# A change to a kernel

A Trainium2 kernel in Tile for eight cores. Each change is traced through the code before it is run; then its result is given, and at the end why.

## The inputs

From the reference program:

~~~python
D_MODEL = 1024
BATCH = 1
SEQ = 512
DEPTH = 2
GRID_W = 64
Q_BLOCK = 128
HEAD_DIM = 64
EPS = 1e-6
A_HEADS = 8
A_KV_HEADS = 2
A_GROUP = A_HEADS // A_KV_HEADS
A_WIDTH = A_HEADS * HEAD_DIM
A_KV_WIDTH = A_KV_HEADS * HEAD_DIM
ROPE_THETA = 10000.0
B_WIDTH = D_MODEL // 2
B_GROUPS = 8
CONV_WIDTH = 31
EVEN_IN = A_WIDTH + 2 * A_KV_WIDTH + 2 * B_WIDTH
EVEN_MIX = A_WIDTH + B_WIDTH
C_HEADS = 8
C_HEAD_DIM = D_MODEL // (2 * C_HEADS)
C_WIDTH = 2 * C_HEADS * C_HEAD_DIM
ODD_IN = 3 * C_WIDTH
REL_BUCKETS = 32
REL_MAX_DIST = 128
MOE_GROUPS = 4
MOE_PER_GROUP = 8
MOE_EXPERTS = MOE_GROUPS * MOE_PER_GROUP
MOE_TOPK = 2
MOE_HIDDEN = 512
MOE_BLOCK = 128
N_EVEN = (DEPTH + 1) // 2
N_ODD = DEPTH // 2
kernel_name = 'hybrid_gqa_conformer_diffattn_hmoe_encoder'
~~~

The reference program's inputs, by name, type and shape, before any split over the cores:

~~~text
x: bfloat16 [1, 512, 1024]
norm_mix: bfloat16 [2, 1024]
norm_ffn: bfloat16 [2, 1024]
norm_final: bfloat16 [1024]
ev_w_in: bfloat16 [1, 1024, 1792]
ev_q_norm: bfloat16 [1, 64]
ev_k_norm: bfloat16 [1, 64]
ev_conv_w: bfloat16 [1, 31, 512]
ev_conv_b: bfloat16 [1, 512]
ev_gn_g: bfloat16 [1, 512]
ev_gn_b: bfloat16 [1, 512]
ev_w_out: bfloat16 [1, 1024, 1024]
od_w_in: bfloat16 [1, 1024, 3072]
od_lam_q1: bfloat16 [1, 64]
od_lam_k1: bfloat16 [1, 64]
od_lam_q2: bfloat16 [1, 64]
od_lam_k2: bfloat16 [1, 64]
od_subln: bfloat16 [1, 128]
od_w_out: bfloat16 [1, 1024, 1024]
rel_bias: bfloat16 [32, 8]
moe_w_group: bfloat16 [2, 1024, 4]
moe_b_group: bfloat16 [2, 4]
moe_w_expert: bfloat16 [2, 1024, 32]
moe_b_expert: bfloat16 [2, 32]
moe_w1: bfloat16 [2, 32, 1024, 512]
moe_w3: bfloat16 [2, 32, 1024, 512]
moe_w2: bfloat16 [2, 32, 512, 1024]
~~~

## The kernel

This version passes the check below. Parts that the changes do not touch are left out, as marked.

~~~python
import math
import numpy as np
import concourse.bass as bass
from concourse import mybir
F32 = mybir.dt.float32
BF = mybir.dt.bfloat16
I32 = mybir.dt.int32
ALU = mybir.AluOpType
ACT = mybir.ActivationFunctionType
AX = mybir.AxisListType
ET = mybir.EngineType
GROUPS = [list(range(8))]
LAM_INIT = 0.8 - 0.6 * math.exp(-0.3)
def input_shard_spec():
    a8 = ("core_a", "core_b", "hbm")
    return {
        "rel_bias": (None, a8),
        "ev_conv_w": (None, None, a8),
        "ev_conv_b": (None, a8),
        "ev_gn_g": (None, a8),
        "ev_gn_b": (None, a8),
    }
def _bucket(rel):
    nb, max_exact = 16, 8
    ret = np.where(rel > 0, nb, 0)
    n = np.abs(rel)
    nf = np.maximum(n, 1).astype(np.float32)
    large = max_exact + (
        np.log(nf / np.float32(max_exact)) / np.float32(math.log(128 / max_exact)) * np.float32(nb - max_exact)
    ).astype(np.int32)
    large = np.minimum(large, nb - 1)
    return ret + np.where(n < max_exact, n, large)
def _constants():
# ... lines 34 to 44 left out
    cf[:, 256:288] = np.tile(64.0 * np.arange(4) + 1, 8)[None, :]
    cf[:, 288:352] = (p[:, None] % 64 == np.arange(64)[None, :]) - 1.0 / 64
    cf[:, 352:368] = np.tile(64 + 128.0 * np.arange(4), 4)[None, :]
# ... lines 48 to 65 left out
def kernel(tc, ins, outs):
    import ml_dtypes
    nc = tc.nc
    ins = {k: v[tuple(slice(None) for _ in v.shape)] for k, v in ins.items()}
    pin = [False]
    class Ordered:
        def __init__(self, eng):
            self.eng = eng
        def __getattr__(self, name):
            f = getattr(self.eng, name)
            if not pin[0] or not callable(f):
                return f
            def call(*a, **k):
                r = f(*a, **k)
                if isinstance(r, bass.BassInstruction):
                    tc.keep_in_program_order(r)
                return r
            return call
    V, S, T, P, D = (Ordered(e) for e in (nc.vector, nc.scalar, nc.tensor, nc.gpsimd, nc.sync))
# ... lines 85 to 90 left out
    bvec_d = nc.dram_tensor("bvec_scratch", [1, 1024], BF)
# ... lines 92 to 94 left out
    with contextlib.ExitStack() as es:
        cpool = es.enter_context(tc.tile_pool(name="consts", bufs=1))
        wpool = es.enter_context(tc.tile_pool(name="weights", bufs=1))
        sp = es.enter_context(tc.tile_pool(name="work", bufs=1))
        sm = es.enter_context(tc.tile_pool(name="small", bufs=1))
        s2p = es.enter_context(tc.tile_pool(name="mid", bufs=2))
        psp = es.enter_context(tc.psum_pool(name="ps", bufs=8))
        def ps(dt=F32):
            return psp.tile([128, 512 if dt == F32 else 1024], dt, tag="ps", name="ps")
        pin[0] = True
        rowa = cpool.tile([8, 128], BF, name="rowa")
        P.dma_start(out=rowa[:], in_=ins["norm_mix"][0:1].rearrange("l (k p) -> (l k) p", p=128))
        rowq = sp.tile([1, 128], BF, name="rowq")
        P.dma_start(out=rowq[:, 0:64], in_=ins["ev_q_norm"])
        P.dma_start(out=rowq[:, 64:128], in_=ins["ev_k_norm"])
        cB = cpool.tile([128, 896], BF, name="cB")
        D.dma_start(out=cB[:], in_=cb_d[:, :])
        win = ins["ev_w_in"][0].rearrange("(k p) n -> p k n", p=128)
        wz = wpool.tile([128, 8, 384], BF, tag="wz", name="wz")
        kvh = pid_sp // 4
        x = ins["x"]
        xf = sp.tile([128, 4, 1024], BF, tag="bigA", name="xf")
# ... lines 117 to 122 left out
        rope = sp.tile([128, 2, 4, 64], F32, tag="f1", name="rope")
        D.dma_start(out=rope[:].rearrange("p a c d -> p (a c d)"), in_=rope_d[:, :])
        cF = cpool.tile([128, 536], F32, name="cF")
# ... lines 126 to 128 left out
        rows = cpool.tile([36, 128], BF, name="rows")
        V.memset(rows[:], 0.0)
        cw2 = cpool.tile([16, 128], BF, name="cw2")
        V.memset(cw2[:], 0.0)
        rowp = sp.tile([1, 72], BF, name="rowp")
        rown = sp.tile([1, 1024], BF, tag="hT", name="rown")
        lamv = cpool.tile([1, 4, 64], BF, name="lamv")
        rbc = cpool.tile([32, 1], BF, name="rbc")
        ohs = sp.tile([32, 1024], BF, tag="oneT", name="ohs")
        wrb = sp.tile([128, 2, 8, 36], BF, tag="xb", name="wrb")
        P.dma_start(out=cw2[0:16, 0:64], in_=ins["ev_conv_w"][0, 0:31:2, :])
        P.dma_start(out=cw2[0:15, 64:128], in_=ins["ev_conv_w"][0, 1:31:2, :])
        P.dma_start(out=rows[33:34, 64:128], in_=ins["ev_gn_g"])
        P.dma_start(out=rows[34:35, 64:128], in_=ins["ev_gn_b"])
        P.dma_start(out=rows[35:36, 64:128], in_=ins["ev_conv_b"])
# ... lines 144 to 157 left out
        xown = sp.tile([128, 512], BF, name="xown")
        for dh in range(2):
            D.dma_start(out=xown[dh * 64:(dh + 1) * 64, :],
                        in_=x[0, bass.ds(pid_sp * 64, 64), dh * 512:(dh + 1) * 512])
        pin[0] = False
        def after(inst, *deps):
            for d in deps:
                tc.add_manual_dep(inst.ins, d.ins.name,
                                  mybir.DependencyInfo(mybir.DependencyClass.Sync, mybir.DependencyReason.DATA),
                                  reason="dma window")
        def load(which, gate=()):
            for f in which:
                after(f(), *gate)
        def moe_tiles():
            return (wpool.tile([128, 4, 8, 512], BF, tag="w1", name="w1"),
                    wpool.tile([128, 4, 8, 512], BF, tag="w3", name="w3"),
                    wpool.tile([128, 4, 4, 1024], BF, tag="w2", name="w2"))
        def moe_loads(l, tiles):
            res = []
            for t, n in zip(tiles, ("moe_w1", "moe_w3", "moe_w2")):
                res.append([
                    (lambda t=t, n=n, g=g: D.dma_start(
                        out=t[:, g],
                        in_=ins[n][l, bass.ds(pid_sp + g * 8, 1)].rearrange("o (k p) n -> p (o k) n", p=128)))
                    for g in range(4)])
            return res
        wout = wpool.tile([128, 8, 1024], BF, tag="wout", name="wout")
        wo = ins["ev_w_out"][0].rearrange("(s r p) n -> s p r n", s=2, p=64)
        moe_w = moe_tiles()
# ... lines 187 to 189 left out
        identB = cB[:, 0:128]
        identF = cF[:, 0:128]
        flip = [0]
        def evac(out, in_, scale=None):
            flip[0] ^= 1
            if flip[0]:
                if scale is None:
                    V.tensor_copy(out, in_)
                else:
                    V.tensor_scalar(out, in_, scale, None, ALU.mult)
            else:
                if scale is None:
                    S.copy(out, in_)
                else:
                    S.activation(out, in_, ACT.Copy, scale=scale)
        def rsq(ap):
            n = ap.free_size()
            mh = cF[:, 528:528 + n]
            if len(ap.shape) == 3:
                mh = mh.rearrange("p (a b) -> p a b", a=ap.shape[1])
            P.tensor_tensor(ap, ap, mh, ALU.pow)
        def rstd_of(xt):
            junk = sm.tile([128, 512], BF, name="junk")
            ss = sm.tile([128, 1], F32, name="ss")
            S.activation(junk[:], xt, ACT.Square, accum_out=ss[:])
            pq = ps()
            T.matmul(pq[:, 0:1], lhsT=cF[:, 128:256], rhs=ss[:], start=True, stop=True)
            r = sm.tile([128, 1], F32, name="rstd")
            V.tensor_scalar(r[:], pq[:, 0:1], 1e-6, None, ALU.add)
            rsq(r[:])
            return r
        def normalise(pn, pes, smes, ch):
            rse = s2p.tile([128, 1], F32, name="rse")
            V.reciprocal(rse[:], smes[ch][:])
            V.tensor_scalar(pn[:, ch, :], pes[ch][:], rse[:], None, ALU.mult)
        def transpose_p(pT, pn, kcs):
            for kc in kcs:
                px = ps(BF)
                for ch in range(4):
                    T.transpose(px[:, ch * 128:(ch + 1) * 128], pn[:, ch, kc * 128:(kc + 1) * 128], identB)
                evac(pT[:, kc, :], px[:, 0:512])
        def exchange(dst, src, **kw):
            with tc.collective(replica_groups=GROUPS, shared_outs=[dst], sems=1) as cc:
                (r,) = cc.sems
                n = cc.remote_dma_broadcast_einops(dst, src, remote_sem=r, **kw)
                cc.wait_inc(r, 16, acquire=[dst])
        def out_proj(mix, wt, xres, name, hook):
            po = ps()
            for r in range(8):
                for dh in range(2):
                    mm = T.matmul(po[dh * 64:(dh + 1) * 64, :], lhsT=mix[:, r, :],
                                  rhs=wt[:, r, dh * 512:(dh + 1) * 512], start=(r == 0), stop=(r == 7))
                    if r == 0 and dh == 0:
                        hook(mm)
            xo = sp.tile([128, 512], F32, tag=name, name=name)
            V.tensor_tensor(xo[:], po[:], xres, ALU.add)
            return xo
        def moe(l, x1, weights, name, hook):
            w1, w3, w2 = weights
            px = ps()
            for c in range(4):
                T.transpose(px[:, c * 128:(c + 1) * 128], x1[:, c * 128:(c + 1) * 128], identF)
            r = rstd_of(x1[:])
            xT = sp.tile([128, 4, 2, 2, 64], F32, tag="f2", name="xT")
            pxv = px[:].rearrange("p (c h t) -> p c h t", c=4, h=2)
            V.tensor_copy(xT[:, :, :, 0, :], pxv)
            S.copy(xT[:, :, :, 1, :], pxv)
            msg = sp.tile([128, 512], BF, tag="msg", name="msg")
            V.tensor_scalar(msg[:], x1[:], r[:], None, ALU.mult)
# ... lines 259 to 263 left out
            lg = sm.tile([128, 36], F32, name="lg")
            V.scalar_tensor_tensor(lg[:], plg[:, 0:36], r[:], gbc[:, l * 36:l * 36 + 36], ALU.mult, ALU.add)
            gm = sm.tile([128, 1], F32, name="gm")
            V.reduce_max(gm[:], lg[:, 0:4], axis=AX.X)
            oh = sm.tile([128, 4], F32, name="oh")
            V.tensor_scalar(oh[:], lg[:, 0:4], gm[:], 1.0, ALU.is_ge, ALU.subtract)
            em = sm.tile([128, 32], F32, name="em")
# ... lines 271 to 273 left out
            m8 = sm.tile([128, 8], F32, name="m8")
            V.max(m8[:], em[:])
            nm = sm.tile([128, 2], F32, name="nm")
            V.tensor_scalar(nm[:, 0:1], m8[:, 0:1], -1.0, None, ALU.mult)
            V.tensor_scalar(nm[:, 1:2], gm[:], -1.0, None, ALU.mult)
            ee = sm.tile([128, 32], F32, name="ee")
            S.activation(ee[:], em[:], ACT.Exp, bias=nm[:, 0:1])
            ge = sm.tile([128, 4], F32, name="ge")
            gs = sm.tile([128, 1], F32, name="gs")
            S.activation(ge[:], lg[:, 0:4], ACT.Exp, bias=nm[:, 1:2], accum_out=gs[:])
            ex = sm.tile([128, 32], F32, name="ex")
            den = sm.tile([128, 1], F32, name="den")
            V.scalar_tensor_tensor(ex[:], em[:], m8[:, 1:2], ee[:], ALU.is_ge, ALU.mult, accum_out=den[:])
            dg = sm.tile([128, 1], F32, name="dg")
            V.tensor_tensor(dg[:], den[:], gs[:], ALU.mult)
            rd = sm.tile([128, 1], F32, name="rd")
            V.reciprocal(rd[:], dg[:])
            gmsg = sm.tile([128, 32], BF, name="gmsg")
            V.tensor_scalar(gmsg[:], ex[:], rd[:], None, ALU.mult)
            ev = sp.tile([128, 8, 512], BF, tag="bigB", name="ev")
            gev = sm.tile([128, 8, 32], BF, name="gev")
# ... lines 295 to 297 left out
                cc.remote_dma_broadcast_einops(gev[:], gmsg[:], remote_sem=rb, repeat="R p f -> S p R f")
                cc.wait_inc(rb, 16, acquire=[gev[:]])
                cc.wait_inc(ra, 16, acquire=[ev[:]])
            gl = sm.tile([128, 8, 4], F32, name="gl")
            hk = V.tensor_copy(gl[:], gev[:].rearrange("p r (g i) -> p r g i", g=4)[:, :, :, bass.ds(pid_v, 1)]
                          .rearrange("p r g o -> p r (g o)"))
            hook(hk)
            M = sm.tile([128, 9, 4], BF, name="M")
            V.memset(M[:, 8, :], 0.0)
            V.tensor_scalar(M[:, 0:8, :], gl[:], 0.0, None, ALU.is_gt)
            gt = sm.tile([128, 8], BF, name="gt")
            with nc.allow_low_precision(reason="one nonzero term"):
                V.reduce_sum(gt[:], gl[:], axis=AX.X)
            pp = ps()
            pv = pp[:, 0:36].rearrange("p (r e) -> p r e", e=4)
# ... lines 313 to 317 left out
            rk = sm.tile([128, 9, 4], F32, name="rk")
            V.tensor_copy(rk[:], pv)
            t1 = sm.tile([128, 8, 4], F32, name="t1")
            V.scalar_tensor_tensor(t1[:], rk[:, 0:8, :], 64.0, M[:, 0:8, :], ALU.is_lt, ALU.mult)
            t2 = sm.tile([128, 8, 4], F32, name="t2")
            V.tensor_tensor(t2[:], rk[:, 0:8, :], cF[:, 256:288].rearrange("p (r e) -> p r e", e=4), ALU.add)
            t3 = sm.tile([128, 8, 4], F32, name="t3")
            V.tensor_tensor(t3[:], t1[:], t2[:], ALU.mult)
            slot = sm.tile([128, 8], F32, name="slot")
            V.reduce_sum(slot[:], t3[:], axis=AX.X)
            oneh = sp.tile([128, 8, 256], BF, tag="oneh", name="oneh")
            for R in range(8):
                V.tensor_scalar(oneh[:, R, :], cB[:, 256:512], slot[:, R:R + 1], None, ALU.is_equal)
            nr4 = sm.tile([128, 4, 4], F32, name="nr4")
            V.tensor_tensor(nr4[:], rk[:, 8, :].unsqueeze(2).to_broadcast([128, 4, 4]),
                            cF[:, 352:368].rearrange("p (e k) -> p e k", e=4), ALU.is_gt)
            nr = sm.tile([128, 4], F32, name="nr")
            V.reduce_sum(nr[:], nr4[:], axis=AX.X)
            cum = sm.tile([128, 5], F32, name="cum")
# ... lines 337 to 339 left out
            bs = sm.tile([128, 4], F32, name="bs")
            V.tensor_scalar(bs[:], cum[:, 0:4], 128.0, -63.0, ALU.mult, ALU.add)
            o1 = sm.tile([128, 8, 4], F32, name="o1")
            V.scalar_tensor_tensor(o1[:], rk[:, 0:8, :], 64.0, M[:, 0:8, :], ALU.is_ge, ALU.mult)
            o2 = sm.tile([128, 8, 4], F32, name="o2")
            V.tensor_tensor(o2[:], rk[:, 0:8, :], bs[:].unsqueeze(1).to_broadcast([128, 8, 4]), ALU.add)
            V.tensor_tensor(o2[:], o2[:], o1[:], ALU.mult)
            ovs = sm.tile([128, 8], F32, name="ovs")
            V.reduce_sum(ovs[:], o2[:], axis=AX.X)
            ej = sm.tile([1, 8, 4], F32, name="ej")
            V.tensor_tensor(ej[:], cum[0:1, 1:5].unsqueeze(1).to_broadcast([1, 8, 4]),
                            cF[0:1, 368:400].rearrange("p (j e) -> p j e", e=4), ALU.is_le)
            ejs = sm.tile([1, 9], F32, name="ejs")
            V.reduce_sum(ejs[:, 0:8], ej[:], axis=AX.X)
            V.tensor_copy(ejs[:, 8:9], cum[0:1, 4:5])
            eji = sm.tile([1, 9], I32, name="eji")
            V.tensor_copy(eji[:], ejs[:])
            def gather(oh_t, n, xg):
                for c in range(4):
                    pgs = [ps(), ps()]
                    for R in range(8):
                        for dh in range(2):
                            h = slice(dh * 64, dh * 64 + 64)
                            T.matmul(pgs[dh][:, 0:n], lhsT=ev[h, R, c * 128:(c + 1) * 128], rhs=oh_t[h, R, :],
                                     start=(R == 0), stop=(R == 7))
                    for dh in range(2):
                        k = dh * 4 + c
                        evac(xg[:, k, :], pgs[dh][:, 0:n], scale=cols[:, 16 + l * 8 + k:17 + l * 8 + k])
            xg = sp.tile([128, 8, 256], BF, tag="xg", name="xg")
            gather(oneh, 256, xg)
            oneT = sp.tile([128, 2, 512], BF, tag="oneT", name="oneT")
            gsl = sm.tile([128, 2], F32, name="gsl")
# ... lines 372 to 381 left out
            def act_pair(hT, p1, p3, n):
                for o in range(0, n, 256):
                    q = slice(o, o + 256)
                    th = s2p.tile([128, 256], F32, tag="pe0", name="th")
                    S.activation(th[:], p1[:, q], ACT.Tanh, scale=0.5)
                    sg = s2p.tile([128, 256], F32, tag="pe1", name="sg")
                    V.scalar_tensor_tensor(sg[:], th[:], 1.0, p1[:, q], ALU.add, ALU.mult)
                    V.scalar_tensor_tensor(hT[:, q], sg[:], 0.5, p3[:, q], ALU.mult, ALU.mult)
            hT = sp.tile([128, 4, 4, 64], BF, tag="hT", name="hT")
# ... lines 391 to 399 left out
            ysl = sp.tile([128, 2, 1024], BF, tag="ysl", name="ysl")
            for pr_ in range(2):
                for dh in range(2):
                    py = ps()
                    for m in range(4):
                        for q in range(2):
                            T.matmul(py[q * 64:(q + 1) * 64, :], lhsT=hT[:, pr_ * 2 + q, m, :],
                                     rhs=w2[:, pr_ * 2 + q, m, dh * 512:(dh + 1) * 512],
                                     start=(m == 0), stop=(m == 3))
                    evac(ysl[:, pr_, dh * 512:(dh + 1) * 512], py[:], scale=gsl[:, pr_:pr_ + 1])
            ysrc = sp.tile([128, 8, 512], BF, tag="bigA", name="ysrc")
            for s in range(8):
                pc_ = ps()
                for sc in range(2):
                    for dh in range(2):
                        T.matmul(pc_[dh * 64:(dh + 1) * 64, :], lhsT=oneT[:, sc, s * 64:(s + 1) * 64],
                                 rhs=ysl[:, sc, dh * 512:(dh + 1) * 512], start=(sc == 0), stop=(sc == 1))
                evac(ysrc[:, s, :], pc_[:])
            nrv = nc.values_load(eji[0:1, 8:9], min_val=0, max_val=8,
                                 skip_runtime_bounds_check_because="a core has at most 512 tokens over 4 experts")
            with tc.For_i(0, nrv, 1) as j:
                ee_ = nc.values_load(eji[0:1, bass.ds(j, 1)], engines=(ET.PE,), min_val=0, max_val=3,
                                     skip_runtime_bounds_check_because="expert index of a counted round")
                oho = sp.tile([128, 8, 128], BF, tag="oneh", name="oho")
                for R in range(8):
                    V.tensor_scalar(oho[:, R, :], cB[:, 256:384], ovs[:, R:R + 1], None, ALU.is_equal)
                V.tensor_scalar(ovs[:], ovs[:], -128.0, None, ALU.add)
                xo = sp.tile([128, 8, 128], BF, tag="xg", name="xo")
                gather(oho, 128, xo)
                ooT = sp.tile([128, 512], BF, tag="oneT", name="ooT")
# ... lines 430 to 436 left out
                gso = sm.tile([128, 1], F32, name="gso")
# ... lines 438 to 445 left out
                ho = sp.tile([128, 4, 128], BF, tag="hT", name="ho")
                act_pair(ho[:].rearrange("p m s -> p (m s)"), pht[0][:], pht[1][:], 512)
                yo = sp.tile([128, 1024], BF, tag="ysl", name="yo")
# ... lines 449 to 461 left out
            yrec = sp.tile([128, 8, 512], BF, tag="bigB", name="yrec")
# ... lines 463 to 466 left out
            x2 = sp.tile([128, 512], F32, tag=name, name=name)
            V.tensor_tensor(x2[:], psu[:], x1[:], ALU.add)
            return x2
        pin[0] = True
        pa = ps(BF)
        T.transpose(pa[:, 0:8], rowa[:], identB[0:8, 0:8])
        colA = cpool.tile([128, 8], F32, name="colA")
        V.tensor_copy(colA[:], pa[:, 0:8])
        pr = ps()
        T.matmul(pr[:, 0:128], lhsT=cB[0:1, 640:768], rhs=rowq[:], start=True, stop=True)
        gqk = cpool.tile([128, 128], F32, name="gqk")
        V.tensor_copy(gqk[:], pr[:, 0:128])
        wlo = sp.tile([128, 8, 128], BF, tag="xg", name="wlo")
        whi = sp.tile([128, 8, 320], BF, tag="oneh", name="whi")
        for k in range(8):
            S.activation(whi[:, k, 0:128], wz[:, k, 0:128], ACT.Copy, scale=colA[:, k:k + 1])
            V.scalar_tensor_tensor(wlo[:, k, :], wz[:, k, 0:128], colA[:, k:k + 1], whi[:, k, 0:128],
                                   ALU.mult, ALU.subtract)
        hT0 = sp.tile([128, 8, 512], BF, tag="bigB", name="hT0")
        for k in range(8):
            px = ps(BF)
            for ch in range(4):
                T.transpose(px[:, ch * 128:(ch + 1) * 128], xf[:, ch, k * 128:(k + 1) * 128], identB)
            if k % 3 == 2:
                S.copy(hT0[:, k, :], px[:, 0:512])
            else:
                V.tensor_copy(hT0[:, k, :], px[:, 0:512])
        V.tensor_tensor(whi[:, :, 128:192], wz[:, :, 128:192], colA[:].unsqueeze(2).to_broadcast([128, 8, 64]),
                        ALU.mult)
        rg = cpool.tile([128, 4, 2, 64], F32, tag="rg", name="rg")
        rs = cpool.tile([128, 4, 2, 64], F32, name="rs")
        for i in range(2):
            gi = gqk[:, i * 64:(i + 1) * 64]
            P.tensor_tensor(rg[:, :, i, :], rope[:, 0], gi.unsqueeze(1).to_broadcast([128, 4, 64]), ALU.mult)
            g4 = gi.rearrange("p (h s j) -> p h s j", h=2, s=2)
            r4 = rope[:, 1].rearrange("p c (h s j) -> p c h s j", h=2, s=2)
            o4 = rs[:, :, i, :].rearrange("p c (h s j) -> p c h s j", h=2, s=2)
            for s in range(2):
                for h in range(2):
                    P.tensor_tensor(o4[:, :, h, s, :], r4[:, :, h, s, :],
                                    g4[:, h, 1 - s, :].unsqueeze(1).to_broadcast([128, 4, 16]), ALU.mult)
        ss4 = sm.tile([128, 4], F32, name="ss4")
        junk4 = sp.tile([128, 1024], BF, tag="ysl", name="junk4")
        for ch in range(4):
            S.activation(junk4[:], xf[:, ch, :], ACT.Square, accum_out=ss4[:, ch:ch + 1])
        pzs = [ps(), ps()]
        for ch in range(4):
            pz, c = pzs[ch // 2], ch % 2
            for k in range(8):
                T.matmul(pz[:, c * 192:(c + 1) * 192], lhsT=hT0[:, k, ch * 128:(ch + 1) * 128],
                         rhs=whi[:, k, 0:192], start=(k == 0), stop=False)
                T.matmul(pz[:, c * 192:c * 192 + 128], lhsT=hT0[:, k, ch * 128:(ch + 1) * 128],
                         rhs=wlo[:, k, :], start=False, stop=(k == 7))
        V.tensor_tensor(whi[:, :, 192:320], wz[:, :, 192:320], colA[:].unsqueeze(2).to_broadcast([128, 8, 128]),
                        ALU.mult)
        pag = ps()
        for k in range(8):
            T.matmul(pag[:], lhsT=whi[:, k, 192:320], rhs=hT0[:, k, :], start=(k == 0), stop=(k == 7))
        rs4 = sm.tile([128, 4], F32, name="rs4")
        V.tensor_scalar(rs4[:], ss4[:], 1.0 / 1024, 1e-6, ALU.mult, ALU.add)
        ep4 = sm.tile([128, 4], F32, name="ep4")
        V.tensor_scalar(ep4[:], rs4[:], 1e-6, None, ALU.mult)
        rsq(rs4[:])
        prx = ps()
        for ch in range(4):
            T.matmul(prx[:, ch * 128:(ch + 1) * 128], lhsT=rs4[:, ch:ch + 1].to_broadcast([128, 128]), rhs=identF,
                     start=True, stop=True)
        mixs = sp.tile([128, 512], BF, tag="mixs", name="mixs")
        hp = sp.tile([128, 544], BF, name="hp")
        P.memset(hp[:], 0.0)
        qk = sp.tile([128, 4, 5, 64], BF, tag="ysl", name="qk")
        vt = sp.tile([128, 4, 64], BF, name="vt")
        zs = [pz[:, 0:384].rearrange("p (c a d) -> p c a d", c=2, a=3) for pz in pzs]
        st = []
        def rope_a(g):
            z, c0 = zs[g], g * 2
            sq = sm.tile([128, 2, 2, 64], F32, tag="sq%d" % g, name="sq")
            S.activation(sq[:], z[:, :, 0:2, :], ACT.Square)
            s2 = sm.tile([128, 2, 2], F32, tag="s2%d" % g, name="s2")
            V.reduce_sum(s2[:], sq[:], axis=AX.X)
            rq = sm.tile([128, 2, 2], F32, tag="rq%d" % g, name="rq")
            V.scalar_tensor_tensor(rq[:], s2[:], 1.0 / 64, ep4[:, c0:c0 + 2].unsqueeze(2).to_broadcast([128, 2, 2]),
                                   ALU.mult, ALU.add)
            rsq(rq[:])
            st.append((sq, rq))
        def rope_b(g):
            z, c0 = zs[g], g * 2
            ta = sm.tile([128, 2, 2, 64], F32, tag="ta%d" % g, name="ta")
            V.tensor_tensor(ta[:], z[:, :, 0:2, :], rg[:, c0:c0 + 2], ALU.mult)
            tb = st[g][0]
            for c in range(2):
                zz = z[:, c, 0:2, :].rearrange("p a (h s j) -> p (a h) s j", h=2, s=2)
                sv = rs[:, c0 + c].rearrange("p a (h s j) -> p (a h) s j", h=2, s=2)
                tv = tb[:, c].rearrange("p a (h s j) -> p (a h) s j", h=2, s=2)
                for s in range(2):
                    V.tensor_tensor(tv[:, :, s, :], zz[:, :, 1 - s, :], sv[:, :, s, :], ALU.mult)
            V.tensor_tensor(ta[:], ta[:], tb[:], ALU.add)
            return ta
        def rope_c(g, ta):
            c0 = g * 2
            V.tensor_tensor(ta[:], ta[:], st[g][1][:].unsqueeze(3).to_broadcast([128, 2, 2, 64]), ALU.mult)
            for (o, i) in ((0, 0), (2, 1)):
                S.copy(qk[:, c0:c0 + 2, o, :], ta[:, :, i, :])
            V.tensor_tensor(qk[:, c0:c0 + 2, 1:5:3, :], ta[:], qk[:, c0:c0 + 2, 0:3:2, :], ALU.subtract)
            S.copy(qk[:, c0:c0 + 2, 3, :], ta[:, :, 1, :])
        def vcopy(g):
            for c in range(2):
                S.activation(vt[:, g * 2 + c, :], zs[g][:, c, 2, :], ACT.Copy, scale=rs4[:, g * 2 + c:g * 2 + c + 1])
        qT = sp.tile([128, 3, 512], BF, tag="qkT", name="qT")
        def qk_transpose(g):
            for a in (1, 0, 2):
                m = 128 if a < 2 else 64
                px = ps(BF)
                for c in range(2):
                    T.transpose(px[0:m, c * 128:(c + 1) * 128],
                                qk[:, g * 2 + c, 2 * a:min(2 * a + 2, 5), :].rearrange("p a d -> p (a d)"), identB)
                (S.copy if a == 1 else V.tensor_copy)(qT[0:m, a, g * 256:(g + 1) * 256], px[0:m, 0:256])
        rope_a(0)
        t0_ = rope_b(0)
        rope_a(1)
        rope_c(0, t0_)
        t1_ = rope_b(1)
        vcopy(0)
        agc = sp.tile([128, 512], F32, tag="f3", name="agc")
        S.copy(agc[:], pag[:])
        rx = sp.tile([128, 512], F32, tag="f2", name="rx")
        S.copy(rx[:], prx[:])
        P.tensor_tensor(agc[:], agc[:], rx[:], ALU.mult)
        qk_transpose(0)
        rope_c(1, t1_)
        qk_transpose(1)
        thg = sp.tile([64, 512], F32, tag="f1", name="thg")
        S.activation(thg[:], agc[64:128, :], ACT.Tanh, scale=0.5)
        vcopy(1)
        pt = ps(BF)
        T.transpose(pt[:, 0:36], rows[:], identB[0:36, 0:36])
        T.transpose(pt[:, 64:80], cw2[:], identB[0:16, 0:16])
        pT = sp.tile([128, 4, 512], BF, tag="xg", name="pT")
        pn = sp.tile([128, 4, 512], BF, tag="oneh", name="pn")
        pSs = []
        for ch in range(4):
            pS = ps()
            T.matmul(pS[:], lhsT=qT[:, 0, ch * 128:(ch + 1) * 128], rhs=qT[:, 1, :], start=True, stop=False)
            T.matmul(pS[:], lhsT=qT[0:64, 0, ch * 128:(ch + 1) * 128], rhs=qT[0:64, 2, :], start=False, stop=True)
            pSs.append(pS)
        cols = cpool.tile([128, 36], F32, name="cols")
        V.tensor_copy(cols[:], pt[:, 0:36])
        wcol = cpool.tile([128, 16], F32, name="wcol")
        V.tensor_scalar(wcol[:], pt[:, 64:80], 0.5, None, ALU.mult)
        convw = cpool.tile([128, 16, 64], BF, tag="cw", name="convw")
        P.tensor_tensor(convw[:], cF[:, 288:352].unsqueeze(1).to_broadcast([128, 16, 64]),
                        wcol[:].unsqueeze(2).to_broadcast([128, 16, 64]), ALU.mult)
        gnh = cpool.tile([128, 2], F32, name="gnh")
        V.tensor_scalar(gnh[:], cols[:, 33:35], 0.5, None, ALU.mult)
        pc = ps()
        T.matmul(pc[64:128, 0:1], lhsT=cF[64:128, 288:352], rhs=cols[64:128, 35:36], start=True, stop=True)
        cbc = cpool.tile([128, 1], F32, name="cbc")
        V.tensor_copy(cbc[64:128, :], pc[64:128, 0:1])
        V.scalar_tensor_tensor(hp[0:64, 15:527], thg[:], 1.0, agc[0:64, :], ALU.add, ALU.mult)
        P.tensor_copy(hp[64:128, 14:526], hp[0:64, 15:527])
        H = slice(64, 128)
        pcv = ps()
        for j in range(16):
            T.matmul(pcv[H, :], lhsT=convw[:, j, :], rhs=hp[:, 2 * j:2 * j + 512], start=(j == 0), stop=(j == 15))
        pes, smes = [], []
        for ch in range(4):
            mx = s2p.tile([128, 1], F32, name="mx")
            V.reduce_max(mx[:], pSs[ch][:], axis=AX.X)
            nmx = s2p.tile([128, 1], F32, name="nmx")
            V.tensor_scalar(nmx[:], mx[:], -0.125, None, ALU.mult)
            pe = s2p.tile([128, 512], BF, tag="pe0", name="pe")
            sme = s2p.tile([128, 1], F32, name="sme")
            S.activation(pe[:], pSs[ch][:], ACT.Exp, bias=nmx[:], scale=0.125, accum_out=sme[:])
            pes.append(pe)
            smes.append(sme)
            if ch:
                normalise(pn, pes, smes, ch - 1)
        normalise(pn, pes, smes, 3)
        hc = sp.tile([128, 512], F32, tag="f2", name="hc")
        S.activation(hc[H, :], pcv[H, :], ACT.Identity, bias=cbc[H, :])
        sqc = sp.tile([128, 512], BF, tag="sqc", name="sqc")
        S.activation(sqc[H, :], pcv[H, :], ACT.Square, bias=cbc[H, :])
        transpose_p(pT, pn, range(0, 2))
        pvr = ps()
        for ch in range(4):
            T.matmul(pvr[:, ch:ch + 1], lhsT=sqc[H, ch * 128:(ch + 1) * 128], rhs=cB[H, 768:769], start=True, stop=True)
        rcv = sm.tile([128, 4], F32, name="rcv")
# ... lines 654 to 660 left out
        for ch in range(4):
            T.matmul(prb[H, ch * 128:(ch + 1) * 128], lhsT=rcv[:, ch:ch + 1].to_broadcast([128, 64]), rhs=identF,
                     start=True, stop=True)
        rv = sp.tile([128, 512], F32, tag="f3", name="rv")
        V.scalar_tensor_tensor(hc[H, :], hc[H, :], gnh[H, 0:1], prb[H, :], ALU.mult, ALU.mult)
        S.activation(rv[H, :], hc[H, :], ACT.Tanh, bias=gnh[H, 1:2])
        V.tensor_scalar(hc[H, :], hc[H, :], gnh[H, 1:2], None, ALU.add)
        S.copy(mixs[0:64, :], po[0:64, :])
        V.scalar_tensor_tensor(mixs[H, :], rv[H, :], 1.0, hc[H, :], ALU.add, ALU.mult)
        pin[0] = False
        gbc = cpool.tile([128, 72], F32, name="gbc")
        pr2 = ps()
        T.matmul(pr2[:, 0:72], lhsT=cB[0:1, 640:768], rhs=rowp[:], start=True, stop=True)
        V.tensor_copy(gbc[:], pr2[:, 0:72])
        wr = cpool.tile([128, 2, 8, 36], F32, name="wr")
        for l in range(2):
            P.tensor_tensor(wr[:, l], wrb[:, l],
                            cols[:, 16 + l * 8:24 + l * 8].unsqueeze(2).to_broadcast([128, 8, 36]), ALU.mult)
        bv = sp.tile([1, 1024], BF, tag="qkT", name="bv")
        for i in range(2):
            pb = ps()
            T.matmul(pb[0:1, :], lhsT=rbc[:], rhs=ohs[:, i * 512:(i + 1) * 512], start=True, stop=True)
            S.copy(bv[:, i * 512:(i + 1) * 512], pb[0:1, :])
        P.dma_start(out=bvec_d[:, :], in_=bv[:])
        lp = sm.tile([1, 2, 64], F32, name="lp")
        V.tensor_tensor(lp[:], lamv[:, 0:4:2, :], lamv[:, 1:4:2, :], ALU.mult)
        ls = sm.tile([1, 2], F32, name="ls")
        V.reduce_sum(ls[:], lp[:], axis=AX.X)
        le = sm.tile([1, 2], F32, name="le")
        S.activation(le[:], ls[:], ACT.Exp)
        nl = sm.tile([1, 1], F32, name="nl")
        V.scalar_tensor_tensor(nl[:], le[:, 1:2], -LAM_INIT, le[:, 0:1], ALU.add, ALU.subtract)
        pl = ps()
        T.matmul(pl[:, 0:1], lhsT=cF[0:1, 400:528], rhs=nl[:], start=True, stop=True)
        nlam = cpool.tile([128, 1], F32, name="nlam")
        V.tensor_copy(nlam[:], pl[:, 0:1])
        gfin = cpool.tile([128, 512], F32, tag="rg", name="gfin")
        pg = ps()
        for dh in range(2):
            T.matmul(pg[dh * 64:(dh + 1) * 64, :], lhsT=cB[0:1, 640:704],
                     rhs=rown[:, dh * 512:512 + dh * 512], start=True, stop=True)
        S.copy(gfin[:], pg[:])
        toep = cpool.tile([128, 896], BF, tag="cw", name="toep")
        bsrc = bvec_d[:, :]
        P.dma_start(out=toep[:], in_=bass.AP(bsrc.tensor, 0, [[1, 128], [1, 896]]))
        mix = sp.tile([128, 8, 64], BF, tag="mix", name="mix")
        exchange(mix[:], mixs[:].rearrange("p (s t) -> p s t", s=8), rearrange="R p S t -> S p R t")
        def w1hook(mm):
            load([l1_[3], l3_[3], l2_[0]], gate=(mm,))
        def w2hook(mm):
            load([l2_[1], l2_[2], l2_[3]]
                 + [lambda i=i: D.dma_start(out=wod[:, :, i * 128:(i + 1) * 128],
                                            in_=wodd[:, :, bass.ds(pid_sp * 128 + i * 1024, 128)]) for i in range(3)]
                 + [lambda: D.dma_start(out=wout1[:], in_=ins["od_w_out"][0].rearrange("(r p) n -> p r n", p=128))],
                 gate=(mm,))
        x1 = out_proj(mix, wout, xown[:], "x1", w1hook)
        wod = wpool.tile([128, 8, 384], BF, tag="wz", name="wod")
        wodd = ins["od_w_in"][0].rearrange("(k p) n -> p k n", p=128)
        wout1 = wpool.tile([128, 8, 1024], BF, tag="wout", name="wout1")
        x2 = moe(0, x1, moe_w, "x2", w2hook)
        moe_w1 = moe_tiles()
        m1_, m3_, m2_ = moe_loads(1, moe_w1)
        r = rstd_of(x2[:])
        xb = sp.tile([128, 512], BF, tag="xb", name="xb")
        V.tensor_scalar(xb[:], x2[:], r[:], None, ALU.mult)
        px = ps(BF)
        for c in range(4):
            T.transpose(px[:, c * 128:(c + 1) * 128], xb[:, c * 128:(c + 1) * 128], identB)
        hsrc = sp.tile([128, 4, 2, 64], BF, name="hsrc")
        V.tensor_tensor(hsrc[:], px[:, 0:512].rearrange("p (c h t) -> p c h t", c=4, h=2),
                        cols[:, 8:16].rearrange("p (h c) -> p c h", h=2).unsqueeze(3).to_broadcast([128, 4, 2, 64]),
                        ALU.mult)
        hall = sp.tile([128, 8, 512], BF, tag="bigA", name="hall")
        exchange(hall[:], hsrc[:].rearrange("p c h t -> p (c h t)"), repeat="R p f -> S p R f")
        h5 = hall[:].rearrange("p r (k t) -> p r k t", k=8)
        def wk(k, i):
            c, dh = k // 2, k % 2
            return wod[:, dh * 4 + c, i * 128:(i + 1) * 128]
        qkT = sp.tile([128, 2, 512], BF, tag="qkT", name="qkT")
# ... lines 740 to 747 left out
        vd = sp.tile([128, 4, 128], BF, name="vd")
# ... lines 749 to 755 left out
        pT = sp.tile([128, 4, 512], BF, tag="xg", name="pT1")
        pn = sp.tile([128, 4, 512], BF, tag="oneh", name="pn1")
        for ch in range(4):
            pes, rss = [], []
            pSs = [ps(), ps()]
            for c in range(2):
                h = slice(c * 64, c * 64 + 64)
                T.matmul(pSs[c][:], lhsT=qkT[h, 0, ch * 128:(ch + 1) * 128], rhs=qkT[h, 1, :], start=True, stop=False)
            for c in range(2):
                T.matmul(pSs[c][:], lhsT=cB[:, 128:256], rhs=toep[:, 384 - 128 * ch:896 - 128 * ch],
                         start=False, stop=True)
            for c in range(2):
                mx = s2p.tile([128, 1], F32, name="mx")
                V.reduce_max(mx[:], pSs[c][:], axis=AX.X)
                nmx = s2p.tile([128, 1], F32, name="nmx")
                V.tensor_scalar(nmx[:], mx[:], -0.125, None, ALU.mult)
                pe = s2p.tile([128, 512], BF, tag="pe%d" % c, name="pe")
                sme = s2p.tile([128, 1], F32, tag="sme%d" % c, name="sme")
                S.activation(pe[:], pSs[c][:], ACT.Exp, bias=nmx[:], scale=0.125, accum_out=sme[:])
                rse = s2p.tile([128, 1], F32, tag="rse%d" % c, name="rse")
                V.reciprocal(rse[:], sme[:])
                if c == 1:
                    V.tensor_tensor(rse[:], rse[:], nlam[:], ALU.mult)
                pes.append(pe)
                rss.append(rse)
            p2 = s2p.tile([128, 512], BF, name="p2")
            V.tensor_scalar(p2[:], pes[1][:], rss[1][:], None, ALU.mult)
            V.scalar_tensor_tensor(pn[:, ch, :], pes[0][:], rss[0][:], p2[:], ALU.mult, ALU.add)
        transpose_p(pT, pn, range(4))
        poo = ps()
        for ch in range(4):
# ... lines 787 to 789 left out
        sqo = sp.tile([128, 4, 128], F32, tag="f3", name="sqo")
        S.activation(sqo[:].rearrange("p c d -> p (c d)"), poo[:], ACT.Square)
        so = sm.tile([128, 4], F32, name="so")
# ... lines 793 to 795 left out
        on = sp.tile([128, 4, 128], BF, tag="sqc", name="on")
# ... lines 797 to 799 left out
        for ch in range(4):
            T.transpose(pot[:, ch * 128:(ch + 1) * 128], on[:, ch, :], identB)
        mixs1 = sp.tile([128, 512], BF, tag="mixs", name="mixs1")
        V.tensor_scalar(mixs1[:], pot[:, 0:512], cols[:, 32:33], 1.0 - LAM_INIT, ALU.mult, ALU.mult)
        mix1 = sp.tile([128, 8, 64], BF, tag="mix", name="mix1")
        exchange(mix1[:], mixs1[:].rearrange("p (s t) -> p s t", s=8), rearrange="R p S t -> S p R t")
        x3 = out_proj(mix1, wout1, x2[:], "x1", lambda mm: load([m1_[3], m3_[3], m2_[0]], gate=(mm,)))
        x4 = moe(1, x3, moe_w1, "x2", lambda mm: load(m2_[1:], gate=(mm,)))
        r = rstd_of(x4[:])
        fo = sp.tile([128, 512], BF, tag="xb", name="fo")
        V.scalar_tensor_tensor(fo[:], x4[:], r[:], gfin[:], ALU.mult, ALU.mult)
        fall = sp.tile([128, 8, 512], BF, tag="bigA", name="fall")
        exchange(fall[:], fo[:], repeat="R p f -> S p R f")
        ov = outs[0][0].rearrange("(r t) (h f) -> h t r f", t=64, h=2)
        for dh in range(2):
            D.dma_start(out=ov[dh], in_=fall[dh * 64:(dh + 1) * 64, :, :])
~~~

## The check

Each version is built for the chip and then run in the instruction-level simulator with its race detector on. The run must end, and the outputs must be finite and agree with the reference within bounds. A version can fail by a data race, a semaphore race, a deadlock, NaN or inf, wrong values, a read of memory that it has not written, or a refusal by the build. The simulator fills memory that was never written with NaN and refuses most reads of bytes that still belong to an earlier tile. Tile gives a tile its slot at its first write; tiles of one tag take their slots in the order in which the code first writes them, while other ready work may be reordered; a deadlock over slots is found when the kernel is built. The race detector takes semaphore waits and drains, with what follows from them, as order. Queue order serves between TensorE's matmuls and transposes, except in the row-tile case below; on another engine it does not order a compute instruction's write after an earlier compute instruction's read, whatever the distance. It also counts as data races, when nothing orders them, two engines on one PSUM bank and 32-partition quadrant, reads included; two matmuls from different row tiles of one tiling mode into one bank and quadrant; and two Pool instructions in which different Q7 cores both read or both write the same 16 partitions, the cores being counted from each operand's start partition. A wait on an engine's compute instruction covers its earlier compute instructions. Most reads of SBUF or PSUM bytes last written under another tensor's name are refused, padding included.

## Change 1, to the kernel above

~~~diff
--- before.py
+++ after.py
@@ -233,6 +233,12 @@
                 (r,) = cc.sems
                 n = cc.remote_dma_broadcast_einops(dst, src, remote_sem=r, **kw)
                 cc.wait_inc(r, 16, acquire=[dst])
+        def warm(n):
+            pw = ps()
+            was, pin[0] = pin[0], True
+            for _ in range(n):
+                T.matmul(pw[:], lhsT=identB, rhs=cB[:, 0:512], start=True, stop=True)
+            pin[0] = was
         def out_proj(mix, wt, xres, name, hook):
             po = ps()
             for r in range(8):
@@ -244,7 +250,7 @@
             xo = sp.tile([128, 512], F32, tag=name, name=name)
             V.tensor_tensor(xo[:], po[:], xres, ALU.add)
             return xo
-        def moe(l, x1, weights, name, hook):
+        def moe(l, x1, weights, name, hook, extra=None):
             w1, w3, w2 = weights
             px = ps()
             for c in range(4):
@@ -298,6 +304,8 @@
                 cc.remote_dma_broadcast_einops(gev[:], gmsg[:], remote_sem=rb, repeat="R p f -> S p R f")
                 cc.wait_inc(rb, 16, acquire=[gev[:]])
                 cc.wait_inc(ra, 16, acquire=[ev[:]])
+            if extra is not None:
+                extra()
             gl = sm.tile([128, 8, 4], F32, name="gl")
             hk = V.tensor_copy(gl[:], gev[:].rearrange("p r (g i) -> p r g i", g=4)[:, :, :, bass.ds(pid_v, 1)]
                           .rearrange("p r g o -> p r (g o)"))
@@ -482,15 +490,21 @@
             S.activation(whi[:, k, 0:128], wz[:, k, 0:128], ACT.Copy, scale=colA[:, k:k + 1])
             V.scalar_tensor_tensor(wlo[:, k, :], wz[:, k, 0:128], colA[:, k:k + 1], whi[:, k, 0:128],
                                    ALU.mult, ALU.subtract)
+        ss4 = sm.tile([128, 4], F32, name="ss4")
+        junk4 = sp.tile([128, 1024], BF, tag="ysl", name="junk4")
+        def square_x(ch):
+            S.activation(junk4[:], xf[:, ch, :], ACT.Square, accum_out=ss4[:, ch:ch + 1])
         hT0 = sp.tile([128, 8, 512], BF, tag="bigB", name="hT0")
         for k in range(8):
             px = ps(BF)
             for ch in range(4):
                 T.transpose(px[:, ch * 128:(ch + 1) * 128], xf[:, ch, k * 128:(k + 1) * 128], identB)
-            if k % 3 == 2:
+            if k == 7:
                 S.copy(hT0[:, k, :], px[:, 0:512])
             else:
                 V.tensor_copy(hT0[:, k, :], px[:, 0:512])
+            if k in (1, 3, 5):
+                square_x(k // 2)
         V.tensor_tensor(whi[:, :, 128:192], wz[:, :, 128:192], colA[:].unsqueeze(2).to_broadcast([128, 8, 64]),
                         ALU.mult)
         rg = cpool.tile([128, 4, 2, 64], F32, tag="rg", name="rg")
@@ -505,10 +519,7 @@
                 for h in range(2):
                     P.tensor_tensor(o4[:, :, h, s, :], r4[:, :, h, s, :],
                                     g4[:, h, 1 - s, :].unsqueeze(1).to_broadcast([128, 4, 16]), ALU.mult)
-        ss4 = sm.tile([128, 4], F32, name="ss4")
-        junk4 = sp.tile([128, 1024], BF, tag="ysl", name="junk4")
-        for ch in range(4):
-            S.activation(junk4[:], xf[:, ch, :], ACT.Square, accum_out=ss4[:, ch:ch + 1])
+        square_x(3)
         pzs = [ps(), ps()]
         for ch in range(4):
             pz, c = pzs[ch // 2], ch % 2
@@ -519,6 +530,9 @@
                          rhs=wlo[:, k, :], start=False, stop=(k == 7))
         V.tensor_tensor(whi[:, :, 192:320], wz[:, :, 192:320], colA[:].unsqueeze(2).to_broadcast([128, 8, 128]),
                         ALU.mult)
+        pt = ps(BF)
+        T.transpose(pt[:, 0:36], rows[:], identB[0:36, 0:36])
+        T.transpose(pt[:, 64:80], cw2[:], identB[0:16, 0:16])
         pag = ps()
         for k in range(8):
             T.matmul(pag[:], lhsT=whi[:, k, 192:320], rhs=hT0[:, k, :], start=(k == 0), stop=(k == 7))
@@ -584,6 +598,15 @@
         rope_a(0)
         t0_ = rope_b(0)
         rope_a(1)
+        cols = cpool.tile([128, 36], F32, name="cols")
+        V.tensor_copy(cols[:], pt[:, 0:36])
+        wcol = cpool.tile([128, 16], F32, name="wcol")
+        V.tensor_scalar(wcol[:], pt[:, 64:80], 0.5, None, ALU.mult)
+        convw = cpool.tile([128, 16, 64], BF, tag="cw", name="convw")
+        P.tensor_tensor(convw[:], cF[:, 288:352].unsqueeze(1).to_broadcast([128, 16, 64]),
+                        wcol[:].unsqueeze(2).to_broadcast([128, 16, 64]), ALU.mult)
+        gnh = cpool.tile([128, 2], F32, name="gnh")
+        V.tensor_scalar(gnh[:], cols[:, 33:35], 0.5, None, ALU.mult)
         rope_c(0, t0_)
         t1_ = rope_b(1)
         vcopy(0)
@@ -598,9 +621,8 @@
         thg = sp.tile([64, 512], F32, tag="f1", name="thg")
         S.activation(thg[:], agc[64:128, :], ACT.Tanh, scale=0.5)
         vcopy(1)
-        pt = ps(BF)
-        T.transpose(pt[:, 0:36], rows[:], identB[0:36, 0:36])
-        T.transpose(pt[:, 64:80], cw2[:], identB[0:16, 0:16])
+        pc = ps()
+        T.matmul(pc[64:128, 0:1], lhsT=cF[64:128, 288:352], rhs=cols[64:128, 35:36], start=True, stop=True)
         pT = sp.tile([128, 4, 512], BF, tag="xg", name="pT")
         pn = sp.tile([128, 4, 512], BF, tag="oneh", name="pn")
         pSs = []
@@ -609,25 +631,7 @@
             T.matmul(pS[:], lhsT=qT[:, 0, ch * 128:(ch + 1) * 128], rhs=qT[:, 1, :], start=True, stop=False)
             T.matmul(pS[:], lhsT=qT[0:64, 0, ch * 128:(ch + 1) * 128], rhs=qT[0:64, 2, :], start=False, stop=True)
             pSs.append(pS)
-        cols = cpool.tile([128, 36], F32, name="cols")
-        V.tensor_copy(cols[:], pt[:, 0:36])
-        wcol = cpool.tile([128, 16], F32, name="wcol")
-        V.tensor_scalar(wcol[:], pt[:, 64:80], 0.5, None, ALU.mult)
-        convw = cpool.tile([128, 16, 64], BF, tag="cw", name="convw")
-        P.tensor_tensor(convw[:], cF[:, 288:352].unsqueeze(1).to_broadcast([128, 16, 64]),
-                        wcol[:].unsqueeze(2).to_broadcast([128, 16, 64]), ALU.mult)
-        gnh = cpool.tile([128, 2], F32, name="gnh")
-        V.tensor_scalar(gnh[:], cols[:, 33:35], 0.5, None, ALU.mult)
-        pc = ps()
-        T.matmul(pc[64:128, 0:1], lhsT=cF[64:128, 288:352], rhs=cols[64:128, 35:36], start=True, stop=True)
-        cbc = cpool.tile([128, 1], F32, name="cbc")
-        V.tensor_copy(cbc[64:128, :], pc[64:128, 0:1])
-        V.scalar_tensor_tensor(hp[0:64, 15:527], thg[:], 1.0, agc[0:64, :], ALU.add, ALU.mult)
-        P.tensor_copy(hp[64:128, 14:526], hp[0:64, 15:527])
         H = slice(64, 128)
-        pcv = ps()
-        for j in range(16):
-            T.matmul(pcv[H, :], lhsT=convw[:, j, :], rhs=hp[:, 2 * j:2 * j + 512], start=(j == 0), stop=(j == 15))
         pes, smes = [], []
         for ch in range(4):
             mx = s2p.tile([128, 1], F32, name="mx")
@@ -639,7 +643,15 @@
             S.activation(pe[:], pSs[ch][:], ACT.Exp, bias=nmx[:], scale=0.125, accum_out=sme[:])
             pes.append(pe)
             smes.append(sme)
-            if ch:
+            if ch == 0:
+                cbc = cpool.tile([128, 1], F32, name="cbc")
+                V.tensor_copy(cbc[64:128, :], pc[64:128, 0:1])
+                V.scalar_tensor_tensor(hp[0:64, 15:527], thg[:], 1.0, agc[0:64, :], ALU.add, ALU.mult)
+                P.tensor_copy(hp[64:128, 14:526], hp[0:64, 15:527])
+                pcv = ps()
+                for j in range(16):
+                    T.matmul(pcv[H, :], lhsT=convw[:, j, :], rhs=hp[:, 2 * j:2 * j + 512], start=(j == 0), stop=(j == 15))
+            else:
                 normalise(pn, pes, smes, ch - 1)
         normalise(pn, pes, smes, 3)
         hc = sp.tile([128, 512], F32, tag="f2", name="hc")
@@ -667,7 +679,10 @@
         V.tensor_scalar(hc[H, :], hc[H, :], gnh[H, 1:2], None, ALU.add)
         S.copy(mixs[0:64, :], po[0:64, :])
         V.scalar_tensor_tensor(mixs[H, :], rv[H, :], 1.0, hc[H, :], ALU.add, ALU.mult)
+        warm(12)
         pin[0] = False
+        mix = sp.tile([128, 8, 64], BF, tag="mix", name="mix")
+        exchange(mix[:], mixs[:].rearrange("p (s t) -> p s t", s=8), rearrange="R p S t -> S p R t")
         gbc = cpool.tile([128, 72], F32, name="gbc")
         pr2 = ps()
         T.matmul(pr2[:, 0:72], lhsT=cB[0:1, 640:768], rhs=rowp[:], start=True, stop=True)
@@ -676,35 +691,6 @@
         for l in range(2):
             P.tensor_tensor(wr[:, l], wrb[:, l],
                             cols[:, 16 + l * 8:24 + l * 8].unsqueeze(2).to_broadcast([128, 8, 36]), ALU.mult)
-        bv = sp.tile([1, 1024], BF, tag="qkT", name="bv")
-        for i in range(2):
-            pb = ps()
-            T.matmul(pb[0:1, :], lhsT=rbc[:], rhs=ohs[:, i * 512:(i + 1) * 512], start=True, stop=True)
-            S.copy(bv[:, i * 512:(i + 1) * 512], pb[0:1, :])
-        P.dma_start(out=bvec_d[:, :], in_=bv[:])
-        lp = sm.tile([1, 2, 64], F32, name="lp")
-        V.tensor_tensor(lp[:], lamv[:, 0:4:2, :], lamv[:, 1:4:2, :], ALU.mult)
-        ls = sm.tile([1, 2], F32, name="ls")
-        V.reduce_sum(ls[:], lp[:], axis=AX.X)
-        le = sm.tile([1, 2], F32, name="le")
-        S.activation(le[:], ls[:], ACT.Exp)
-        nl = sm.tile([1, 1], F32, name="nl")
-        V.scalar_tensor_tensor(nl[:], le[:, 1:2], -LAM_INIT, le[:, 0:1], ALU.add, ALU.subtract)
-        pl = ps()
-        T.matmul(pl[:, 0:1], lhsT=cF[0:1, 400:528], rhs=nl[:], start=True, stop=True)
-        nlam = cpool.tile([128, 1], F32, name="nlam")
-        V.tensor_copy(nlam[:], pl[:, 0:1])
-        gfin = cpool.tile([128, 512], F32, tag="rg", name="gfin")
-        pg = ps()
-        for dh in range(2):
-            T.matmul(pg[dh * 64:(dh + 1) * 64, :], lhsT=cB[0:1, 640:704],
-                     rhs=rown[:, dh * 512:512 + dh * 512], start=True, stop=True)
-        S.copy(gfin[:], pg[:])
-        toep = cpool.tile([128, 896], BF, tag="cw", name="toep")
-        bsrc = bvec_d[:, :]
-        P.dma_start(out=toep[:], in_=bass.AP(bsrc.tensor, 0, [[1, 128], [1, 896]]))
-        mix = sp.tile([128, 8, 64], BF, tag="mix", name="mix")
-        exchange(mix[:], mixs[:].rearrange("p (s t) -> p s t", s=8), rearrange="R p S t -> S p R t")
         def w1hook(mm):
             load([l1_[3], l3_[3], l2_[0]], gate=(mm,))
         def w2hook(mm):
@@ -713,11 +699,41 @@
                                             in_=wodd[:, :, bass.ds(pid_sp * 128 + i * 1024, 128)]) for i in range(3)]
                  + [lambda: D.dma_start(out=wout1[:], in_=ins["od_w_out"][0].rearrange("(r p) n -> p r n", p=128))],
                  gate=(mm,))
+        late = {}
+        def late_constants():
+            bv = sp.tile([1, 1024], BF, tag="qkT", name="bv")
+            for i in range(2):
+                pb = ps()
+                T.matmul(pb[0:1, :], lhsT=rbc[:], rhs=ohs[:, i * 512:(i + 1) * 512], start=True, stop=True)
+                S.copy(bv[:, i * 512:(i + 1) * 512], pb[0:1, :])
+            P.dma_start(out=bvec_d[:, :], in_=bv[:])
+            lp = sm.tile([1, 2, 64], F32, name="lp")
+            V.tensor_tensor(lp[:], lamv[:, 0:4:2, :], lamv[:, 1:4:2, :], ALU.mult)
+            ls = sm.tile([1, 2], F32, name="ls")
+            V.reduce_sum(ls[:], lp[:], axis=AX.X)
+            le = sm.tile([1, 2], F32, name="le")
+            S.activation(le[:], ls[:], ACT.Exp)
+            nl = sm.tile([1, 1], F32, name="nl")
+            V.scalar_tensor_tensor(nl[:], le[:, 1:2], -LAM_INIT, le[:, 0:1], ALU.add, ALU.subtract)
+            pl = ps()
+            T.matmul(pl[:, 0:1], lhsT=cF[0:1, 400:528], rhs=nl[:], start=True, stop=True)
+            nlam = cpool.tile([128, 1], F32, name="nlam")
+            V.tensor_copy(nlam[:], pl[:, 0:1])
+            gfin = cpool.tile([128, 512], F32, tag="rg", name="gfin")
+            pg = ps()
+            for dh in range(2):
+                T.matmul(pg[dh * 64:(dh + 1) * 64, :], lhsT=cB[0:1, 640:704],
+                         rhs=rown[:, dh * 512:512 + dh * 512], start=True, stop=True)
+            S.copy(gfin[:], pg[:])
+            toep = cpool.tile([128, 896], BF, tag="cw", name="toep")
+            bsrc = bvec_d[:, :]
+            P.dma_start(out=toep[:], in_=bass.AP(bsrc.tensor, 0, [[1, 128], [1, 896]]))
+            late.update(toep=toep, nlam=nlam, gfin=gfin)
         x1 = out_proj(mix, wout, xown[:], "x1", w1hook)
         wod = wpool.tile([128, 8, 384], BF, tag="wz", name="wod")
         wodd = ins["od_w_in"][0].rearrange("(k p) n -> p k n", p=128)
         wout1 = wpool.tile([128, 8, 1024], BF, tag="wout", name="wout1")
-        x2 = moe(0, x1, moe_w, "x2", w2hook)
+        x2 = moe(0, x1, moe_w, "x2", w2hook, late_constants)
         moe_w1 = moe_tiles()
         m1_, m3_, m2_ = moe_loads(1, moe_w1)
         r = rstd_of(x2[:])
@@ -762,7 +778,7 @@
                 h = slice(c * 64, c * 64 + 64)
                 T.matmul(pSs[c][:], lhsT=qkT[h, 0, ch * 128:(ch + 1) * 128], rhs=qkT[h, 1, :], start=True, stop=False)
             for c in range(2):
-                T.matmul(pSs[c][:], lhsT=cB[:, 128:256], rhs=toep[:, 384 - 128 * ch:896 - 128 * ch],
+                T.matmul(pSs[c][:], lhsT=cB[:, 128:256], rhs=late["toep"][:, 384 - 128 * ch:896 - 128 * ch],
                          start=False, stop=True)
             for c in range(2):
                 mx = s2p.tile([128, 1], F32, name="mx")
@@ -775,7 +791,7 @@
                 rse = s2p.tile([128, 1], F32, tag="rse%d" % c, name="rse")
                 V.reciprocal(rse[:], sme[:])
                 if c == 1:
-                    V.tensor_tensor(rse[:], rse[:], nlam[:], ALU.mult)
+                    V.tensor_tensor(rse[:], rse[:], late["nlam"][:], ALU.mult)
                 pes.append(pe)
                 rss.append(rse)
             p2 = s2p.tile([128, 512], BF, name="p2")
@@ -807,7 +823,7 @@
         x4 = moe(1, x3, moe_w1, "x2", lambda mm: load(m2_[1:], gate=(mm,)))
         r = rstd_of(x4[:])
         fo = sp.tile([128, 512], BF, tag="xb", name="fo")
-        V.scalar_tensor_tensor(fo[:], x4[:], r[:], gfin[:], ALU.mult, ALU.mult)
+        V.scalar_tensor_tensor(fo[:], x4[:], r[:], late["gfin"][:], ALU.mult, ALU.mult)
         fall = sp.tile([128, 8, 512], BF, tag="bigA", name="fall")
         exchange(fall[:], fo[:], repeat="R p f -> S p R f")
         ov = outs[0][0].rearrange("(r t) (h f) -> h t r f", t=64, h=2)
~~~

### Trace

1. Hunks in order.
   - `warm(n)`: one tile of tag `ps`, n matmuls from `cB`.
   - `moe(..., extra=None)`, with `extra()` run after the two-semaphore collective and before `gl`.
   - `ss4` and `junk4` (tag `ysl`) move above the `hT0` loop and three of the four squares into it; ScalarE's evacuations shrink to k = 7.
   - The `pt` transposes move ahead of `pag`.
   - `cols`, `wcol`, `convw` (tag `cw`) and `gnh` move between `rope_a(1)` and `rope_c(0)`.
   - `pc` moves ahead of the four `pS`.
   - `cbc`, `hp` and `pcv` move into the ch == 0 branch.
   - `warm(12)`, then the `mix` exchange moves ahead of `gbc`.
   - `bv` (tag `qkT`), `nlam`, `gfin` (tag `rg`) and `toep` (tag `cw`) move into `late_constants`; three reads go through `late`.

2. `warm`. `was, pin[0] = pin[0], True` builds its right side first, so `was` is True at the only call and True is put back; `pin[0] = False` follows. Operands: `identB` is [128,128] bf16, `cB[:, 0:512]` lies within 896 columns, and the output is 512 fp32, one 2 KiB bank. `cB` is filled whole by `D.dma_start(out=cB[:], in_=cb_d[:, :])`. Its contents come from partly left-out lines, but `pw` is never read, so no output receives them. Each matmul has `start=True`, so none adds to stale data. All twelve are full-array TensorE writes in one queue; the Trainium skill's PSUM page says such writes land in issue order. Can `pw` wait for its slot for ever? The earlier printed `ps` readers, `S.copy(mixs[0:64, :], po[0:64, :])` among them, need nothing from `pw`. Closed.

3. Squares. k = 1, 3, 5 give `square_x(0)`, `(1)`, `(2)`, and `square_x(3)` follows the loop, so all four columns of `ss4` are written before `V.tensor_scalar(rs4[:], ss4[:], ...)`. Is a column missed or `junk4` late? `ss4` and `junk4` are created above the loop. Successive writes of `junk4` are tracked overlaps of one tile. `qk`, the next printed `ysl` tile, is first written in `rope_c(0)`, after all four. The eight `px` tiles are evacuated by VectorE for k = 0..6 and ScalarE for k = 7, each bank by one engine only. `hT0` is complete before the `pz` matmuls, through tracked reads.

4. Early `pt`. It reads `rows[:]`, [36,128], and `cw2[:]`, [16,128]. Both are memset whole and then loaded by DMAs in code ahead of the main section; some row loads are in left-out lines, but no printed line writes `rows` between the new and old positions. Is something unwritten read? `cw2[15, 64:128]` stays at its memset zero, and only columns 0:36 and 64:80 of `pt` are read, both written. Both transposes start at row tile 0, go to disjoint columns and do not accumulate.

5. PSUM slots through this part. Order: pz0, pz1, pt, pag, prx (five), three px of `qk_transpose(0)` (eight), three px of `qk_transpose(1)`, pc, pS0..3, pcv. The ninth tile needs a release. `pt`'s last readers, `cols` and `wcol`, are issued before `rope_c(0)`. pz0's last reader is `vcopy(0)`, and `pag` and `prx` are copied by ScalarE before the first `qk_transpose`. None of these waits on the ninth tile. pc and pS0..3 take five slots at once and pcv makes six; the six px of the transposes have their copies queued ahead. No cycle over slots.

6. Cross-engine cycle with pinned queues? VectorE runs `rope_a(1)` and then `cols`, needing TensorE's `pt`, which is queued after the second `whi` multiply's code position and before `pag`; `pt` does not need VectorE's later work. Pool runs rsq, rsq, `convw`, then the `agc` product. `convw` waits for `wcol`; `rope_c(0)` waits for an rsq that precedes `convw` on Pool. The order stays acyclic.

7. Pool cores. `P.tensor_copy(hp[64:128, 14:526], hp[0:64, 15:527])` has core 0 writing partitions 64-79, which core 4 wrote in `P.memset(hp[:], 0.0)`. The Trainium skill's GPSIMD page says consecutive Pool instructions are no barrier between cores. Is a wait lost by moving? `V.scalar_tensor_tensor(hp[0:64, 15:527], ...)` overlaps the memset, so it waits for Pool, and the copy waits for that VectorE write; both remain. `agc` is now a Pool product after `convw`, so the same VectorE wait covers `convw` too. The matmuls of `pcv` then read both halves of `hp`, ordering TensorE after the copy.

8. `pc` and the softmax. `pc` reads `cols[64:128, 35:36]`, written by then, and has its own bank; `cbc` reads it at ch 0. `pcv` is 16 matmuls, j = 0 start, j = 15 stop, last columns 30..541 of 544. The copy's end, 526, leaves memset zeros on the right. ch 0 runs the new branch; ch 1, 2, 3 normalise 0, 1, 2, and the call after the loop does 3. With two buffers, ch 2's `pe` waits for normalise(0), issued at ch 1. VectorE's max on each `pS` precedes ScalarE's exp through `nmx`, so the bank is not read by both at once. `hc` (tag `f2`) follows `rx`, whose reader is the Pool product.

9. Exchange moved. `mix` is the first tile of its tag, `mixs` is complete in both halves, and the semaphore and `acquire=[dst]` are unchanged. `gbc` and `wr` are still created before `moe` uses them.

10. `late_constants` and held slots. `ohs` holds `oneT` until the `pb` matmuls; `moe`'s `oneT` is first written after the gather, later in code. `rown` holds `hT` until `pg`; `moe`'s `hT` is later. `bv` comes after `qT` and before `qkT`, with `qT`'s reads all in the main section. `toep` follows `convw`, last read by `pcv`; `gfin` follows `rg`, last read in `rope_b(1)`. `wrb` is read by `wr` before `xb`. Could an intruding tile break a tag order? None of the tiles that `moe` is shown writing before `extra()` (`f2`, `msg`, small ones, `ev`) uses these tags; lines 259-263 and 295-297 are left out, so nothing is assumed of them.

11. `toep` reads DRAM that `bv`'s DMA wrote. The Trainium skill's DMA page says one queue does not order that; the completion must be waited for. Tile derives that edge from the tracked accesses to `bvec_d`, and both DMAs move together. The last element is 127 + 895 = 1022 of 1024.

12. Names: `late.update(...)` runs during `moe(0, ...)`, before attention and `fo` read it; `moe(1, ...)` leaves `extra` as None. `wod`, `wodd` and `wout1` exist before `w2hook` runs. The hook's DMAs wait for `hk`, which does not depend on them. `pb`, `pl` and `pg` add four short-lived `ps` tiles with ScalarE or VectorE readers; `pg`'s two halves are different quadrants, as column tiles. No new SBUF tag appears, so no growth is seen.

13. No fault was followed to a failure. The riskiest new access is the late read of `ohs` and `rown` in slots that `moe` reuses; it is closed by `extra()` standing before `gl`, ahead of the gather and of `moe`'s `oneT` and `hT`. The forecast is a pass, with some doubt left for the omitted lines.

Verdict before the run: it passes the check (chance of passing: 83 in 100).

### Result

The version passed the check.

## Why change 1 passed

A near version deadlocked:

~~~text
concourse.bass_interp.DeadlockException: Deadlock detected!
Tile yrec_1538 (needed by I-1539, InstRemoteDMABroadcastHostgenTriggerAnt from kernel.py::232) is waiting for a slot of tag 'bigB' of pool 'work' (bufs=1); all of that tag's slots are held by ev_685.
Tile oneT_843 (needed by I-855, InstTensorCopy from kernel.py::197) is waiting for a slot of tag 'oneT' (without tag= or offset=, a tile's tag is its name) of pool 'work' (bufs=1); all of that tag's slots are held by ohs_144.
[cut]
~~~

From that version to this one:

~~~diff
--- before.py
+++ after.py
@@ -305,4 +305,6 @@
                 cc.wait_inc(rb, 16, acquire=[gev[:]])
                 cc.wait_inc(ra, 16, acquire=[ev[:]])
+            if extra is not None:
+                extra()
             gl = sm.tile([128, 8, 4], F32, name="gl")
             hk = V.tensor_copy(gl[:], gev[:].rearrange("p r (g i) -> p r g i", g=4)[:, :, :, bass.ds(pid_v, 1)]
@@ -422,6 +424,4 @@
                                  rhs=ysl[:, sc, dh * 512:(dh + 1) * 512], start=(sc == 0), stop=(sc == 1))
                 evac(ysrc[:, s, :], pc_[:])
-            if extra is not None:
-                extra()
             nrv = nc.values_load(eji[0:1, 8:9], min_val=0, max_val=8,
                                  skip_runtime_bounds_check_because="a core has at most 512 tokens over 4 experts")
~~~

The easiest place to break is slot reuse around `late_constants()`. `ohs` holds the only `oneT` slot until the `pb` matmuls read it, and `rown` holds `hT` until the `pg` matmuls. `moe` writes its own `oneT` and `hT` later. The line that keeps this right is `extra()` directly before `gl`, so both last reads come in code before those writes.

The near version ran `extra()` only after `evac(ysrc[:, s, :], pc_[:])`. Its message says `oneT_843`, needed by a tensor copy, waits for tag `oneT`, "held by ohs_144". The slot's release needs the `pb` matmuls. Although they are unpinned, their tiles share tag `ps` with the earlier `pc_` tiles, whose matmuls read `oneT`. Tiles of one tag are first written in code order, so `pb` could not go ahead: the message does not print that link, but the check's rule and the printed lines give it. The `yrec`/`ev` line on `bigB` is likely downstream, since `gather` reads `ev` again in the counted loop.

The deciding rule, from the check's text and the message: with `bufs=1`, a new tile's first write needs the old tile's last read, which must not depend on it. Before the change these reads stood ahead of `moe`. Tile finds this while building, so no program reaches a chip; the passing version on a chip is not run.

The trace in hindsight. The forecast was right. Step 10 decided it: `ohs` "holds `oneT` until the `pb` matmuls", with `moe`'s `oneT` later; step 13 names the closing line, `extra()` before `gl`. It did not spell out how `ps` order would turn a later call into a cycle. Recounted: four added `ps` tiles in `late_constants`, `toep`'s last element 1022 of 1024, last conv columns 30 to 541 of 544. Step 10 left open what the omitted lines before `extra()` write, and step 2 closed the slot for `pw` on the printed readers alone; the pass settles both for the build and simulator.

To carry over. When constants are computed later inside a function that reuses their source tiles' tags, check that the last read of each old tile comes in code before the function's first write of the same tag. Check also that this read's PSUM tile does not queue behind work needing the new tile.
